# A change to a kernel

A Trainium2 kernel in Tile. Each change is traced through the code before it is run; then its result is given, and at the end why.

## The inputs

From the reference program:

~~~python
D_MODEL = 1024
BATCH = 1
SEQ = 1024
DEPTH = 1
CHUNK = 64
D_SHORT = D_MODEL
D_CONF = D_MODEL
SHORT_K = 3
CONF_K = 31
D_FF = -(-8 * D_MODEL // (3 * 256)) * 256
N_MOD = 6
EPS = 1e-6
LN_EPS = 1e-5
SPLITS = (D_SHORT, 2 * D_SHORT, 3 * D_SHORT,
          3 * D_SHORT + D_CONF, 3 * D_SHORT + 2 * D_CONF,
          3 * D_SHORT + 2 * D_CONF + D_MODEL)
D_IN = 3 * D_SHORT + 2 * D_CONF + 2 * D_MODEL
kernel_name = 'hybrid_shortconv_conformer_gated_block'
_drawn_inputs = setup_inputs
def setup_inputs(seed: int = 0) -> dict:
    key = jax.random.key(seed)
    ks = jax.random.split(key, 20)
    n = jax.random.normal
    d = D_MODEL
    return {
        'x': n(ks[0], (BATCH, SEQ, d), jnp.float32),
        'c': n(ks[1], (BATCH, d), jnp.float32),
        'w_ada': n(ks[2], (DEPTH, d, N_MOD * d), jnp.float32) * (0.5 * d ** -0.5),
        'b_ada': n(ks[3], (DEPTH, N_MOD * d), jnp.float32) * 0.02,
        'norm_mix_g': 1.0 + 0.05 * n(ks[4], (DEPTH, d), jnp.float32),
        'w_in': n(ks[5], (DEPTH, d, D_IN), jnp.float32) * d ** -0.5,
        'conv_short_w': n(ks[6], (DEPTH, SHORT_K, D_SHORT), jnp.float32) * SHORT_K ** -0.5,
        'w_short_out': n(ks[7], (DEPTH, D_SHORT, d), jnp.float32) * D_SHORT ** -0.5,
        'conv_conf_w': n(ks[8], (DEPTH, CONF_K, D_CONF), jnp.float32) * CONF_K ** -0.5,
        'conv_conf_b': n(ks[9], (DEPTH, D_CONF), jnp.float32) * 0.02,
        'conf_ln_g': 1.0 + 0.05 * n(ks[10], (DEPTH, D_CONF), jnp.float32),
        'conf_ln_b': n(ks[11], (DEPTH, D_CONF), jnp.float32) * 0.02,
        'w_conf_out': n(ks[12], (DEPTH, D_CONF, d), jnp.float32) * D_CONF ** -0.5,
        'w_o': n(ks[13], (DEPTH, d, d), jnp.float32) * d ** -0.5,
        'norm_ffn_g': 1.0 + 0.05 * n(ks[14], (DEPTH, d), jnp.float32),
        'w_ffn_in': n(ks[15], (DEPTH, d, 2 * D_FF), jnp.float32) * d ** -0.5,
        'w_ffn_out': n(ks[16], (DEPTH, D_FF, d), jnp.float32) * D_FF ** -0.5,
        'final_norm_g': 1.0 + 0.05 * n(ks[17], (d,), jnp.float32),
    }
def setup_inputs(seed=0):
    import zlib
    import numpy as np
    out = dict(_drawn_inputs(seed))
    spreads = {}
    factors = {'norm_mix_g': 3.012,
     'conv_conf_b': 25.169,
     'conf_ln_g': 46.514,
     'conf_ln_b': 64.0,
     'norm_ffn_g': 4.231}
    for name, (base, spread) in spreads.items():
        noise = np.random.default_rng([zlib.crc32(name.encode()), seed]).standard_normal(out[name].shape)
        drawn = base * np.exp(spread * noise) if base else spread * noise
        out[name] = __import__('jax').numpy.asarray(drawn.astype(out[name].dtype))
    for name, factor in factors.items():
        out[name] = (out[name] * factor).astype(out[name].dtype)
    return out
~~~

## The kernel

This version passes the check below. Parts that the changes do not touch are left out, as marked.

~~~python
from contextlib import ExitStack
import numpy as np
import concourse.bass as bass
import concourse.tile as tile
from concourse import mybir
from concourse._compat import with_exitstack
F32 = mybir.dt.float32
F32R = mybir.dt.float32r
AF = mybir.ActivationFunctionType
ALU = mybir.AluOpType
P = 128
D = 1024
T = 1024
H = 512
KC = D // P
DFF = 2816
FC = DFF // P
SK = 3
CK = 31
EPS = 1e-6
LN_EPS = 1e-5
V_GMIX, V_GFFN, V_GFIN, V_LNG, V_LNB, V_CB = (8 * i for i in range(6))
V_SW = 48
V_CW = V_SW + SK * KC
V_ADA = V_CW + CK * KC
NV = V_ADA + 48
ADA_ORDER = [b for k in range(KC) for b in (8 + k, k)] + list(range(16, 48))
# ... lines 28 to 35 stand in the diff
PRODUCTS = "1265734"
# ... lines 37 to 45 stand in the diff
        return ctx.enter_context(tc.tile_pool(name=name, bufs=bufs, **kw))
    def open_pool(name, bufs, stack=None, **kw):
        p = tc.tile_pool(name=name, bufs=bufs, reuse_waits="tile", **kw)
        return p, (stack.enter_context(p) if stack else p.__enter__())
    def close(*pools):
        for p, _ in reversed(pools):
            p.__exit__(None, None, None)
    cp = pool("const", 1)
    fill = pool("fill", 1)
    tp = pool("t", 58)
    rawp = pool("raw", 3)
    whp = pool("wh", 3)
# ... lines 58 to 67 stand in the diff
        return tp.tile([P, H], dt, tag="t", name=name)
    def s_tile(name, dt=F32):
        return hl_tile(name, dt)
    def g_tile(name):
        return gsp.tile([P, H], F32, tag="gs", name=name)
    def f32(t):
        return t.bitcast(F32)
    halves = (slice(0, H), slice(H, T))
    nc.gpsimd.memset(fill.tile([P, FILL], F32, name="fill"), 0.0)
    vec = cp.tile([P, NV], F32, name="vec")
    cs = cp.tile([P, D], F32, name="cs")
    ones = cp.tile([P, P], F32, name="ones")
    nc.vector.memset(ones, 1.0)
    eps1 = cp.tile([P, 1], F32, name="eps1")
    nc.vector.memset(eps1, EPS)
    eps2 = cp.tile([P, 1], F32, name="eps2")
    nc.vector.memset(eps2, LN_EPS)
# ... lines 85 to 95 stand in the diff
    def load(src, n=1024):
        raw = raw_tile(n)
        nc.sync.dma_start(raw, src)
        return raw
    def weights(src, n=1024, after=(), lo_engine=nc.vector):
        return split_w(load(src, n), n, after, lo_engine)
    def split_w(raw, n, after=(), lo_engine=nc.vector):
        wh = whp.tile([P, 1024], F32R, tag="wh", name="wh")[:, :n]
        wl = wlp.tile([P, 1024], F32R, tag="wl", name="wl")[:, :n]
        with ExitStack() as order:
            for ins in after:
                order.enter_context(tc.issue_after(ins))
# ... lines 108 to 118 stand in the diff
        fetch(ahead + 1)
        return ready.pop(0)
    def fetch(n):
        while plan and len(ready) < n:
            unit = plan.pop(0)
            ready.append(unit() if callable(unit) else weights(*unit))
    def modulation(i, raw=None):
        b = ADA_ORDER[i]
        if raw is None:
            raw = load(ada[i])
        else:
            nc.sync.dma_start(raw, ada[i])
        nc.vector.tensor_tensor_reduce(
            out=raw, in0=raw, in1=cs, scale=1.0, scalar=col(V_ADA, b),
            op0=ALU.mult, op1=ALU.add, accum_out=modc(b),
        )
    def affine(dst, k, sc, g):
        nc.vector.scalar_tensor_tensor(
            out=dst[:, k : k + 1], in0=modc(sc + k), scalar=1.0, in1=col(g, k),
            op0=ALU.add, op1=ALU.mult,
        )
    def mm3(outs, wsl, w, xs, first, last, again=False):
        wh, wl = w[0][:, wsl], w[1][:, wsl]
        for ps, (xh, xl) in zip(outs, xs):
            nc.tensor.matmul(ps, wh, xh, start=first, stop=False, skip_group_check=again)
            nc.tensor.matmul(ps, wh, xl, start=False, stop=False, skip_group_check=again)
        for ps, (xh, _) in zip(outs, xs):
            mm3.ins = nc.tensor.matmul(ps, wl, xh, start=False, stop=last, skip_group_check=again).ins
    def col_block(w, act, hs, name):
        outs = [ps_tile(f"{name}{h}") for h in hs]
# ... lines 149 to 159 stand in the diff
        nc.scalar.activation(t, ss, AF.Ln, bias=eps)
        exp = nc.scalar.activation(r, t, AF.Exp, scale=-0.5)
        return ss, eps, r, t, exp.ins
    def rstd_end(ss, eps, r, t, exp):
        nc.vector.scalar_tensor_tensor(out=t, in0=r, scalar=-0.5, in1=r, op0=ALU.mult, op1=ALU.mult)
        nc.vector.scalar_tensor_tensor(out=t, in0=ss, scalar=eps, in1=t, op0=ALU.add, op1=ALU.mult)
        nc.vector.scalar_tensor_tensor(out=r, in0=t, scalar=1.5, in1=r, op0=ALU.add, op1=ALU.mult)
        return r
    def rstd(*args):
        return rstd_end(*rstd_start(*args))
    def load_ln(ins):
        with tc.issue_after(ins):
            nc.scalar.activation(cp.tile([P, 1], F32, name="ln"), ones[:, :1], AF.Ln)
    def modulate(src, r, scale, shift, name):
        begin = nc.vector.scalar_tensor_tensor(out=src, in0=src, scalar=scale, in1=r, op0=ALU.mult, op1=ALU.mult)
        hi, lo = hl_tile(name + "h"), hl_tile(name + "l")
        act = nc.scalar.activation(hi, src, AF.Identity, bias=shift)
# ... lines 177 to 182 stand in the diff
        return [(next_w(), act(k)) for k in range(n)]
    def row_blocks(act, n, name, ops=(), unit=lambda k: next_w()):
        outs = [ps_tile(f"{name}{o}") for o in range(n)]
        ops = list(ops)
        for k in range(KC):
            if k == len(ops):
                xs = act(k)
                ops.append((unit(k), xs))
            if k == KC - 2:
                continue
            for o in range(n):
                for kk in range(KC - 2, KC) if k == KC - 1 else (k,):
                    w, xs = ops[kk]
                    mm3([outs[o]], slice(o * P, o * P + P), w, [xs], kk == 0, kk == KC - 1)
        return outs
    x = {}
    def squares_x(h):
        for k in range(KC):
            x[k, h] = s_tile(f"x{k}{h}")
            nc.sync.dma_start(x[k, h], xT[k, :, halves[h]])
            sq = g_tile("sq")
            nc.scalar.activation(sq, x[k, h], AF.Square, scale=1.0 / 32.0)
            if k == 0:
                acc = sq
            else:
                eng = nc.gpsimd if h else nc.vector
                eng.tensor_tensor(acc, acc, sq, ALU.add)
        return acc
    def norm_start(acc, name, n=H, tile_of=g_tile):
        ss = ps_tile("ss")
# ... lines 213 to 231 stand in the diff
    nc.sync.dma_start(vec, vecs)
    silu = nc.scalar.activation(cs, cs, AF.Silu)
    load_ln(silu.ins)
    def lead_w(k):
        return weights(w_first[k], LEAD * P, modulate.ins[:1], nc.gpsimd if k > X1_AT + 2 else nc.vector)
    def act_x(k, h):
        nonlocal rx_1
        if h == 0:
            with ExitStack() as after:
                if k:
                    after.enter_context(tc.issue_after(modulate.ins[0]))
                for i in range(2 * k, 2 * k + 2):
                    modulation(i, ucp.tile([P, T + CK - 1], F32, tag="uc", name="ada")[:, :D])
            affine(aff1, k, 8, V_GMIX)
        hT[k][h] = modulate(x[k, h], rx_1 if h else rx_0, aff1[:, k : k + 1], modc(k), f"h{k}{h}")
        if h == 0:
            if k == X1_AT:
                rx_1 = squares_x(1)
            elif k == X1_AT + 2:
                with tc.issue_after(mm3.ins), tc.issue_after(modulate.ins[1]):
                    rx_1 = norm_start(rx_1, "rx1")
            elif k == X1_AT + 3:
                with tc.issue_after(modulate.ins[2]):
                    rx_1 = rstd_end(*rx_1)
        return hT[k][h]
    rx_1 = None
    for h in range(2):
# ... lines 259 to 319 stand in the diff
            nc.vector.tensor_tensor(cv[j], cv[j], mu, ALU.subtract)
            for h in range(2):
                sq = g_tile("sq")
                nc.scalar.activation(sq, cv[j][:, halves[h]], AF.Square, scale=1.0 / 32.0)
                if j == 0:
                    sqs[h] = sq
                else:
                    nc.vector.tensor_tensor(sqs[h], sqs[h], sq, ALU.add)
        return sqs
    def ln_rstd(sqs):
        rl = []
        for h in range(2):
            vps = ps_tile("var")
# ... lines 333 to 374 stand in the diff
        nc.scalar.activation(z, z, AF.Silu, bias=col(V_LNB, k), scale=col(V_LNG, k))
        return split(z, s_tile, "zs")
    mg = [[None, None] for _ in range(KC)]
    def join(o, h, g):
        nc.vector.tensor_tensor(g, g, ma[o, h], ALU.add)
        mg[o][h] = split(g, hl_tile, f"mg{o}{h}")
    ops = ()
    for h in range(2):
        yb = row_blocks(lambda k: act_b(k, h), KC, "yb", ops)
        if h == 0:
            ops = first_operands(lambda k: act_b(k, 1))
# ... lines 386 to 392 stand in the diff
                join(o - 4, h, gs[o - 4])
        for o in range(KC - 4, KC):
            join(o, h, gs[o])
    x1 = [None] * KC
    x1_dram = [dram.tile([P, T], F32, name=f"x1_dram{j}") for j in range(KC)]
    def mix(j, h):
        xr = g_tile("xr")
        nc.gpsimd.dma_start(xr, xT[j, :, halves[h]])
        (o,) = col_block(next_w(), mg, (h,), "mix")
        if h == 0:
            x1[j] = ucp.tile([P, T + CK - 1], F32, tag="uc", name=f"x1{j}")[:, :T]
        dst = x1[j][:, halves[h]]
        nc.vector.scalar_tensor_tensor(out=dst, in0=o, scalar=modc(16 + j), in1=xr, op0=ALU.mult, op1=ALU.add)
        nc.gpsimd.dma_start(x1_dram[j][:, halves[h]], dst)
        sq = nc.scalar.activation(xr, dst, AF.Square, scale=1.0 / 32.0)
        if j == KC - 1:
            load_ln(sq.ins)
        if j == 0:
            sums[h] = xr
        else:
            nc.vector.tensor_tensor(sums[h], sums[h], xr, ALU.add)
    def h2_of(k, h, r2, hi_lo=None):
        t = x1[k][:, halves[h]]
        nc.vector.scalar_tensor_tensor(out=t, in0=t, scalar=aff2[:, k : k + 1], in1=r2, op0=ALU.mult, op1=ALU.mult)
        if hi_lo:
            hi, lo = hi_lo
            nc.scalar.activation(hi, t, AF.Identity, bias=modc(24 + k))
            nc.vector.scalar_tensor_tensor(
                out=lo, in0=t, scalar=modc(24 + k), in1=f32(hi), op0=ALU.add, op1=ALU.subtract
# ... lines 422 to 436 stand in the diff
            ts["12"[k // KH]][k % KH] = hl = t_pair(f"h2{k}")
            h2_of(k, 0, r2, hl)
    def norm_2_last(r2):
        r2 = rstd_end(*r2)
        t2 = []
        for k in range(KH):
            h2_of(k, 1, r2)
            b22 = h2_of(k + KH, 1, r2)
            b11, b12 = (x1[k][:, s] for s in halves)
            nc.vector.tensor_tensor(b11, b11, b12, ALU.subtract)
            t2.append(hl_tile("t2", dt=F32))
            minus(t2[k], b11, b22)
            ts["6"][k] = t_pair("t2")
            t_split(t2[k], *ts["6"][k])
        for k in range(KH):
            ts["5"][k] = t_pair("t1")
            t_split(x1[k][:, halves[0]], *ts["5"][k])
        for k in range(KH):
            b12, b22 = x1[k][:, halves[1]], x1[k + KH][:, halves[1]]
            nc.vector.tensor_tensor(b12, b22, b12, ALU.subtract)
            ts["7"][k] = t_pair("t3")
            t_split(b12, *ts["7"][k])
        for k in range(KH):
            ts["3"][k] = t_pair("b22")
            t_split(x1[k + KH][:, halves[1]], *ts["3"][k])
        b21 = [x1[k + KH][:, halves[0]] for k in range(KH)]
        for k in range(KH):
            minus(b21[k], t2[k], b21[k])
# ... lines 465 to 511 stand in the diff
    in_order = [(d, m) for d in range(2) for m in "12"] + [(d, m) for d in range(2) for m in PRODUCTS[2:]]
    in_order += [(d, m) for d in range(2, N_IN) for m in PRODUCTS]
    plan += [in_units[d][m] for d, m in in_order]
    ha = {}
    in_banks = [{} for _ in range(N_IN)]
    def in_tile(d, m):
        if m == "1" or (m == "6" if d == 0 else m == "5" and d > 1):
            return g_tile("g" + m)
        return hl_tile("g" + m, dt=F32) if d == 0 else gip.tile([P, H], F32, tag="g", name="g" + m)
    def in_evac(d):
        def evac(p, m, ps):
            f = 2 * d + p
            if m in "165":
                ha[f, m] = t = in_tile(d, m)
                nc.scalar.copy(t, ps)
            elif m == "2":
                nc.vector.tensor_tensor(ha[f, "1"], ps, ha[f, "1"], ALU.add)
            elif m == "7":
                t = ha[f, "5"]
                nc.vector.tensor_tensor(t, ps, t, ALU.add)
                nc.scalar.activation(t, t, AF.Silu, scale=-1.0)
            elif m == "3":
                t = ha[f, "6"]
                nc.vector.tensor_tensor(t, ps, t, ALU.add)
                nc.vector.tensor_tensor(t, t, ha[f, "5"], ALU.mult)
            else:
                t = gip.tile([P, H], F32, tag="g", name="g4")
                nc.scalar.activation(t, ps, AF.Silu, scale=-1.0)
                nc.vector.tensor_tensor(t, t, ha[f, "1"], ALU.mult)
                ha[f, "4"] = t
        return evac
# ... lines 543 to 548 left out
    def hid_set(d):
        (b11, b12), (b21, b22) = ((ha[2 * d + p, "4"], ha[2 * d + p, "6"]) for p in range(2))
# ... lines 551 to 555 left out
        store((d, "1"), b11)
        store((d, "2"), b21)
        t2 = gip.tile([P, H], F32, tag="g", name="t2")
        nc.vector.tensor_tensor(b11, b11, b12, ALU.subtract)
        minus(t2, b11, b22)
        store((d, "6"), t2)
        store((d, "5"), b11)
        nc.vector.tensor_tensor(b12, b22, b12, ALU.subtract)
        store((d, "7"), b12)
        store((d, "3"), b22)
        minus(b21, t2, b21)
        store((d, "4"), b21)
    def t_load(key):
        hl = t_pair("t")
        for t, s in zip(hl, halves):
            nc.gpsimd.dma_start(t, hid_dram[key][:, s])
        return hl
    to = {}
    def group_load(g, m):
        to[g, m] = [t_load((g * GROUP + i, m)) for i in range(GROUP)]
    def in_product(d, m):
        product(in_banks[d], m, ts[m], in_evac(d))
        if d == N_IN - 1:
            group_load(0, m)
    def norm_2_start():
        nonlocal r2
        r2 = norm_start(sums[1], "r2")
    r2 = None
    product(in_banks[0], "1", ts["1"], in_evac(0), norm_2_start)
    for d, m in in_order[1:4]:
        in_product(d, m)
    norm_2_last(r2)
    close(*phase_1)
    raws.append(open_pool("raw_a", 1, side="right", stack=ctx)[1])
    x1ap = open_pool("x1a", 2, side="right", stack=ctx)[1]
    phase_2 = [open_pool("gi", 7), open_pool("stage", 3, side="right")]
    gip, stagep = (p for _, p in phase_2)
    for d, m in in_order[4:]:
        in_product(d, m)
        if m == PRODUCTS[-1]:
            if 2 <= d < 6:
                for i in range(40 + 2 * (d - 2), 42 + 2 * (d - 2)):
                    modulation(i, x1ap.tile([P, T], F32, tag="x1", name="ada"))
# ... lines 599 to 609 left out
    def out_evac(d):
        def evac(p, m, ps):
            low = m in "574"
            j = 2 * d + p + 4 * low
            dst = x1[j][:, halves[m in "6537"]]
            nc.vector.scalar_tensor_tensor(
                out=dst, in0=ps, scalar=ng2[:, j : j + 1] if low else modc(40 + j), in1=dst, op0=ALU.mult, op1=ALU.add
            )
# ... lines 618 to 620 left out
    for g in range(GROUPS):
        for d in range(2):
            units = dual_units([w_fo[g, d, m] for m in range(4)], n)
            plan += [units[m] for m in PRODUCTS]
    for g in range(GROUPS):
        for d in range(2):
            banks = {}
# ... lines 628 to 646 left out
        return hl_tile(name, dt=F32)
    def on_pool(i, j):
        return i < LAST or j in POOL_LAST
    def piece_out(i, j):
        at, n = PIECES[i]
        h, off = at // H, at % H
        o = ps_tile("y")[:, :n]
        for f in range(REST, FC):
            xs = tuple(t[:, off : off + n] for t in hid[f, h])
            c0 = (j % 4) * P
            mm3([o], slice(c0, c0 + P), ws[f, j // 4], [xs], f == REST, f == FC - 1)
        dst = x1[j][:, at : at + n]
        evac = nc.vector.scalar_tensor_tensor(out=dst, in0=o, scalar=modc(40 + j), in1=dst, op0=ALU.mult, op1=ALU.add)
        piece_out.ins = evac.ins
# ... lines 661 to 670 left out
    def piece_scale(i, rf):
        at, n = PIECES[i]
        m = H // n
        for j in range(0, KC, m):
            ys = wide_tile("y") if m > 1 else x1[j][:, at : at + n]
            ys = ys.rearrange("p (m n) -> p m n", n=n)
            for d in range(m):
                y, src = ys[:, d], x1[j + d][:, at : at + n]
# ... lines 679 to 687 left out
    for i in range(len(PIECES)):
        acc, sqs = sqs[0] if i else None, []
# ... lines 690 to 705 left out
def _cols(w, blocks):
    w = w.reshape(KC, P, -1, P).transpose(2, 1, 0, 3)
    return np.ascontiguousarray(w[blocks]).reshape(len(blocks), P, KC * P)
def _duals(w, rows, ks):
    w = w.reshape(w.shape[0] // P, P, -1, P)
    n = len(rows[0]) // 2
    return np.stack([
        w[list(k)][:, :, list(r)].reshape(len(k), P, n, 2, P).transpose(2, 1, 3, 0, 4).reshape(n, P, -1)
        for r in rows for k in ks
    ], axis=1)
def kernel(**inputs):
# ... lines 717 to 719 left out
    x = i["x"].reshape(T, D)
    vecs = np.concatenate(
        [_chunks(i[n].reshape(-1)) for n in ("norm_mix_g", "norm_ffn_g", "final_norm_g", "conf_ln_g", "conf_ln_b",
                                             "conv_conf_b", "conv_short_w", "conv_conf_w", "b_ada")],
        axis=1,
    )
    w_in = i["w_in"][0]
    j = list(range(KC))
# ... lines 728 to 735 stand in the diff
        "c": i["c"],
# ... lines 737 to 744 stand in the diff
        "w_fo": np.stack([_duals(w_fo, [range(4), range(4, 8)], [range(f, f + 2 * GROUP, 2), range(f + 1, f + 2 * GROUP, 2)])
                          for f in range(0, REST, 2 * GROUP)]),
        "w_last": w_fo[REST * P :].reshape(-1, 2, P, 2, H).transpose(0, 3, 2, 1, 4).reshape(-1, 2, P, 1024),
    }
    nc = bacc.Bacc("TRN2", target_bir_lowering=False, num_devices=1, dynamic_dma_scratch_size=4096)
    feeds, args = {}, []
    for name, a in arrays.items():
        feeds[f"in_{name}"] = np.ascontiguousarray(a)
        args.append(nc.dram_tensor(f"in_{name}", a.shape, F32, kind="ExternalInput").ap())
    args.append(nc.dram_tensor("outT", (KC, P, T), F32, kind="ExternalOutput").ap())
    with tile.TileContext(nc) as tc:
        block_kernel(tc, *args)
    r = run_bass_kernel_spmd(nc, [feeds], core_ids=[0])
    out = r.results[0]["outT"]
    return np.ascontiguousarray(out.reshape(D, T).T).reshape(1, T, D)
~~~

## The check

Each version is built for the chip and then run in the instruction-level simulator with its race detector on. The run must end, and the outputs must be finite and agree with the reference within bounds. A version can fail by a data race, a semaphore race, a deadlock, NaN or inf, wrong values, a read of memory that it has not written, or a refusal by the build. The simulator fills memory that was never written with NaN and refuses most reads of bytes that still belong to an earlier tile. Tile gives a tile its slot at its first write; tiles of one tag take their slots in the order in which the code first writes them, while other ready work may be reordered; a deadlock over slots is found when the kernel is built.

## Change 1, to the kernel above

~~~diff
--- before.py
+++ after.py
@@ -28,8 +28,12 @@
 LEAD = 7
 X1_AT = 2
 AHEAD = 2
-EARLY = 6
-RL_AT = 2
+PAIRS = [
+    ("u", 3), ("p", 0), ("u", 4), ("p", 1), ("u", 5), ("q", 0), ("u", 6), ("p", 2), ("u", 7), ("p", 3),
+    ("q", 2), ("p", 4), ("p", 5), ("p", 6), ("q", 4), ("p", 7), ("q", 6), ("g", ("b", 2), ("b", 3)),
+    ("g", ("b", 4), ("b", 5)), ("g", ("b", 6), ("b", 7)), ("g", ("a", 0), ("a", 1)), ("g", ("a", 2), ("a", 3)),
+    ("g", ("a", 4), ("a", 5)), ("g", ("a", 6), ("a", 7)),
+]
 NORM_AT = 2
 LAG = 2
 POOL_LAST = (0, 3, 5)
@@ -37,9 +41,9 @@
 GROUP, GROUPS = 3, 3
 REST = 2 * GROUP * GROUPS
 PIECES = [(0, 512), (512, 256), (768, 256)]
-FILL = 392
+FILL = 264
 @with_exitstack
-def block_kernel(ctx: ExitStack, tc: tile.TileContext, xT, c, vecs, ada, w_first, w_cols,
+def block_kernel(ctx: ExitStack, tc: tile.TileContext, xT, c, vecs, ada, w_first, w_plain, w_duals,
                  w_short, w_conf, w_o, w_fi, w_fo, w_last, outT):
     nc = tc.nc
     def pool(name, bufs, **kw):
@@ -58,10 +62,10 @@
     wlp = pool("wl", 3)
     psp = pool("ps", 8, space=bass.MemoryType.PSUM)
     dram = pool("scratch", 1, space=bass.MemoryType.DRAM)
-    phase_0 = [open_pool("pc", 2, side="right")]
     gsp = pool("gs", 6)
     phase_1 = [open_pool("uc", 9)]
-    pcp, ucp = (p for _, p in phase_0 + phase_1)
+    ucp = phase_1[0][1]
+    rawbp = pool("raw_b", 2, side="right")
     def ps_tile(name):
         return psp.tile([P, H], F32, tag="ps", name=name)
     def hl_tile(name, dt=F32R):
@@ -85,11 +89,12 @@
     mod = cp.tile([P, 48], F32, name="mod")
     aff1 = cp.tile([P, KC], F32, name="aff1")
     aff2 = cp.tile([P, KC], F32, name="aff2")
+    wsum = cp.tile([P, CK // 2 * KC], F32, name="wsum")
     def col(base, k):
         return vec[:, base + k : base + k + 1]
     def modc(i):
         return mod[:, i : i + 1]
-    raws = [rawp]
+    raws = [rawp] * 3 + [rawbp] * 2
     def raw_tile(n=1024):
         raws.append(raws.pop(0))
         return raws[-1].tile([P, 1024], F32, tag="raw", name="raw")[:, :n]
@@ -108,11 +113,33 @@
             nc.scalar.copy(wh, raw)
             lo_engine.tensor_tensor(wl, raw, f32(wh), ALU.subtract)
         return wh, wl
-    n_lead = (KC - LEAD // 2) * 2 + 3 * KC + KC - 1
+    def dual_units(mats, n, early=False, eng=nc.vector):
+        a = {}
+        def get(*blocks):
+            for b in blocks:
+                a[b] = load(mats[("11", "12", "21", "22").index(b)], n)
+        def unit(m):
+            if early:
+                get(*{"1": ("11",), "2": ("12",), "6": ("21", "22", "11"), "3": ("12",), "4": ("22",)}.get(m, ()))
+            elif m == "1":
+                get("11", "12", "21", "22")
+            if m in "12":
+                return split_w(a["1" + m], n, (), eng)
+            if m == "6":
+                a["s1"] = a["22"] if early else raw_tile(n)
+                eng.tensor_tensor(a["s1"], a["21"], a["22"], ALU.add)
+                eng.tensor_tensor(a["21"], a["21"], a["11"], ALU.add)
+                eng.tensor_tensor(a["11"], a["11"], a["s1"], ALU.add)
+            elif m == "3":
+                eng.tensor_tensor(a["12"], a["12"], a["11"], ALU.add)
+            return split_w(a[{"6": "11", "5": "s1", "7": "21", "3": "12", "4": "22"}[m]], n, (), eng)
+        return {m: (lambda m=m: unit(m)) for m in PRODUCTS}
     plan = [(w_first[k], LEAD * P) for k in range(KC)]
-    plan += [(w_cols[i], 1024) for i in range(n_lead)]
-    plan += [(w_short[k], 1024) for _ in range(2) for k in range(KC)]
-    plan += [(w_cols[n_lead + i], 1024) for i in range(KC)]
+    plan += [(w_plain[0], 1024)]
+    for d in range(len(PAIRS) // 2):
+        units = dual_units([w_duals[d, m] for m in range(4)], 1024, eng=nc.gpsimd)
+        plan += [units[m] for m in PRODUCTS]
+    plan += [(w_short[k], 1024, (), nc.gpsimd) for k in range(KC)]
     plan += [(w[k], 1024) for w in (w_conf, w_o) for _ in range(2) for k in range(KC)]
     ready = []
     def next_w(ahead=AHEAD):
@@ -149,11 +176,33 @@
         for k in range(KC):
             mm3(outs, slice(k * P, k * P + P), w, [act[k][h] for h in hs], k == 0, k == KC - 1)
         return outs
+    def product(banks, m, t, evac=None, between=None):
+        w = next_w()
+        b = {"1": "x", "6": "x", "7": "x", "4": "x", "2": "y", "5": "z", "3": "z"}[m]
+        n = len(t)
+        for p in range(2):
+            if m in "125":
+                banks[b, p] = ps_tile(b)
+            ps = banks[b, p]
+            for k in range(n):
+                c0 = (p * n + k) * P
+                mm3([ps], slice(c0, c0 + P), w, [t[k]], m in "125" and k == 0, k == n - 1, m in "6734")
+            if evac:
+                evac(p, m, ps)
+            if between and p == 0:
+                between()
     def split(src, tile_of, name):
         hi, lo = tile_of(name + "h", dt=F32R), tile_of(name + "l", dt=F32R)
         nc.scalar.copy(hi, src)
         split.ins = nc.vector.tensor_tensor(lo, src, f32(hi), ALU.subtract).ins
         return hi, lo
+    def t_pair(name):
+        return hl_tile(name + "h"), hl_tile(name + "l")
+    def t_split(src, hi, lo):
+        nc.scalar.copy(hi, src)
+        nc.vector.tensor_tensor(lo, src, f32(hi), ALU.subtract)
+    def minus(out, a, b):
+        nc.vector.scalar_tensor_tensor(out=out, in0=a, scalar=-1.0, in1=b, op0=ALU.mult, op1=ALU.subtract)
     def rstd_start(ss, eps, name, n=H, tile_of=g_tile):
         r, t = tile_of(name + "r")[:, :n], tile_of(name + "t")[:, :n]
         ss = ss[:, :n]
@@ -177,6 +226,7 @@
         last = nc.vector.scalar_tensor_tensor(
             out=lo, in0=src, scalar=shift, in1=f32(hi), op0=ALU.add, op1=ALU.subtract
         )
+        nc.scalar.activation(src, src, AF.Identity, bias=shift)
         modulate.ins = begin.ins, act.ins, last.ins
         return hi, lo
     def first_operands(act, n=2):
@@ -213,19 +263,23 @@
         nc.tensor.matmul(ss[:, :n], ones, acc, start=True, stop=True)
         return rstd_start(ss, eps1, name, n, tile_of)
     u = []
-    gb_dram = dram.tile([KC, 2, P, H], F32, name="gb_dram")
+    gate_dram = {(b, j): dram.tile([P, T], F32, name=f"gate_{b}{j}") for b in "ab" for j in range(KC)}
+    def uc_tile(name, n=T + CK - 1, dt=F32):
+        return ucp.tile([P, T + CK - 1], dt, tag="uc", name=name)[:, :n]
+    def u_tile(j):
+        t = uc_tile(f"u{j}")
+        nc.gpsimd.memset(t[:, : CK - 1], 0.0)
+        return t
     def glu(j, h, gl, vc):
         if h == 0:
-            t = ucp.tile([P, T + CK - 1], F32, tag="uc", name=f"u{j}")
-            nc.gpsimd.memset(t[:, : CK - 1], 0.0)
-            u.append(t)
+            u.append(u_tile(j))
         sig = g_tile("sig")
         nc.scalar.activation(sig, gl, AF.Sigmoid)
         nc.vector.tensor_tensor(u[j][:, CK - 1 + h * H : CK - 1 + (h + 1) * H], vc, sig, ALU.mult)
-    def gate_b(j, h, gb):
+    def gate(b, j, h, ps):
         sig = g_tile("sig")
-        nc.scalar.activation(sig, gb, AF.Sigmoid)
-        nc.scalar.dma_start(gb_dram[j, h], sig)
+        nc.scalar.activation(sig, ps, AF.Sigmoid)
+        nc.scalar.dma_start(gate_dram[b, j][:, halves[h]], sig)
     hT = [[None, None] for _ in range(KC)]
     rx_0 = rstd_end(*norm_start(squares_x(0), "rx0"))
     nc.sync.dma_start(cs, c.to_broadcast([P, D]))
@@ -259,61 +313,154 @@
         lead = row_blocks(lambda k: act_x(k, h), LEAD, "lead", **({} if h else {"unit": lead_w}))
         for j in range(LEAD // 2):
             glu(j, h, lead[2 * j], lead[2 * j + 1])
-        gate_b(0, h, lead[-1])
-    def next_cols(name):
-        return col_block(next_w(), hT, (0, 1), name)
-    for j in range(LEAD // 2, KC):
-        gl = next_cols("gl")
-        vc = next_cols("vc")
+        gate("b", 0, h, lead[-1])
+    KH = KC // 2
+    th = {m: [None] * KH for m in PRODUCTS}
+    t2 = []
+    for k in range(KH):
+        (b11, b12), (b21, b22) = ((x[i, 0], x[i, 1]) for i in (k, k + KH))
+        th["1"][k], th["2"][k], th["3"][k] = hT[k][0], hT[k + KH][0], hT[k + KH][1]
+        nc.vector.tensor_tensor(b11, b11, b12, ALU.subtract)
+        t2 = hl_tile("t2", dt=F32)
+        minus(t2, b11, b22)
+        th["6"][k] = t_pair("t2")
+        t_split(t2, *th["6"][k])
+        minus(b21, t2, b21)
+        nc.vector.tensor_tensor(b12, b22, b12, ALU.subtract)
+    for h, ps in enumerate(col_block(next_w(), hT, (0, 1), "gb")):
+        gate("b", 1, h, ps)
+    for m, i, h in (("5", 0, 0), ("7", 0, 1), ("4", KH, 0)):
+        for k in range(KH):
+            th[m][k] = t_pair("t")
+            t_split(x[k + i, h], *th[m][k])
+    sc = [None] * KC
+    q_dram = {}
+    def q_store(j):
         for h in range(2):
-            glu(j, h, gl[h], vc[h])
-    q = {}
-    for j in range(KC):
-        cc = next_cols("cc")
-        vs = next_cols("vs")
-        p = pcp.tile([P, T + SK - 1], F32, tag="pc", name="p")
-        nc.gpsimd.memset(p[:, : SK - 1], 0.0)
-        for h in range(2):
-            c_sb = g_tile("c_sb")
-            nc.scalar.copy(c_sb, cc[h])
-            nc.vector.tensor_tensor(p[:, SK - 1 + h * H : SK - 1 + (h + 1) * H], vs[h], c_sb, ALU.mult)
-        bs = next_cols("bs")
-        for h in range(2):
-            cv = s_tile(f"q{j}{h}")
-            for s in range(SK):
-                src = p[:, h * H + s : h * H + s + H]
-                wt = col(V_SW + s * KC, j)
-                if s == 0:
-                    nc.vector.tensor_scalar(cv, src, wt, None, ALU.mult)
+            s = uc_tile("qs", T, F32R)
+            nc.scalar.copy(s[:, :H], sc[j][:, halves[h]])
+            nc.gpsimd.tensor_tensor(s[:, H:], sc[j][:, halves[h]], f32(s[:, :H]), ALU.subtract)
+            q_dram[j, h] = dram.tile([P, T], F32, name=f"q{j}{h}")
+            nc.sync.dma_start(q_dram[j, h], f32(s))
+    def short_conv(j, p):
+        sc[j] = uc_tile(f"sc{j}", T)
+        nc.scalar.activation(sc[j], p[:, :T], AF.Copy, scale=col(V_SW, j))
+        for s in range(1, SK):
+            nc.vector.scalar_tensor_tensor(
+                out=sc[j], in0=p[:, s : s + T], scalar=col(V_SW + s * KC, j), in1=sc[j], op0=ALU.mult, op1=ALU.add
+            )
+    def plus(out, ps, b):
+        nc.vector.tensor_tensor(out, ps, b, ALU.add)
+    def minus_times(out, a, b):
+        nc.vector.scalar_tensor_tensor(out=out, in0=a, scalar=-1.0, in1=b, op0=ALU.mult, op1=ALU.mult)
+    def win_evac(pairs):
+        st = [{} for _ in pairs]
+        def start(e, kind, j):
+            if kind == "u":
+                u.append(u_tile(j))
+                e["b"] = [u[j][:, CK - 1 + h * H : CK - 1 + (h + 1) * H] for h in range(2)]
+            elif kind == "p":
+                e["p"] = uc_tile(f"p{j}", T + SK - 1)
+                nc.gpsimd.memset(e["p"][:, : SK - 1], 0.0)
+                e["b"] = [e["p"][:, SK - 1 + h * H : SK - 1 + (h + 1) * H] for h in range(2)]
+            elif kind == "g":
+                e["t"] = [uc_tile("sig", T) for _ in range(2)]
+                e["b"], e["c"] = ([t[:, s] for s in halves] for t in e["t"])
+        def evac(i, m, ps):
+            kind, j, *rest = pairs[i]
+            e = st[i]
+            if m == "1":
+                start(e, kind, j)
+                if kind == "q":
+                    e["b"] = [g_tile("m")]
+            if m == "6" and kind == "q":
+                e["b"].append(g_tile("v"))
+            if m in "16":
+                nc.scalar.copy(e["b"][m == "6"], ps)
+            elif m in "23":
+                h = m == "3"
+                b = e["b"][h]
+                plus(b, ps, b)
+                if kind == "u" and h:
+                    nc.vector.tensor_tensor(b, b, e["z"], ALU.mult)
+                elif kind == "p" and h:
+                    minus_times(b, e["z"], b)
+                elif kind == "q":
+                    nc.vector.tensor_tensor(sc[j][:, halves[h]], b, sc[j][:, halves[h]], ALU.mult)
+                elif kind == "g":
+                    nc.scalar.activation(b, b, AF.Sigmoid)
+            elif m == "5":
+                e["z"] = e["c"][1] if kind == "g" else g_tile("z")
+                nc.scalar.copy(e["z"], ps)
+            elif m == "7":
+                plus(e["z"], ps, e["z"])
+                if kind in "ug":
+                    nc.scalar.activation(e["z"], e["z"], AF.Sigmoid, scale=-1.0)
+                elif kind == "q":
+                    minus_times(sc[j + 1][:, halves[1]], e["z"], sc[j + 1][:, halves[1]])
+            else:
+                if kind in "ug":
+                    sig = e["c"][0] if kind == "g" else g_tile("sig")
+                    nc.scalar.activation(sig, ps, AF.Sigmoid, scale=-1.0)
+                if kind == "u":
+                    nc.vector.tensor_tensor(e["b"][0], e["b"][0], sig, ALU.mult)
+                elif kind == "p":
+                    minus_times(e["b"][0], ps, e["b"][0])
+                    short_conv(j, e["p"])
+                elif kind == "q":
+                    minus_times(sc[j + 1][:, halves[0]], ps, sc[j + 1][:, halves[0]])
+                    for i in range(2):
+                        q_store(j + i)
                 else:
-                    nc.vector.scalar_tensor_tensor(out=cv, in0=src, scalar=wt, in1=cv, op0=ALU.mult, op1=ALU.add)
-            nc.vector.tensor_tensor(cv, bs[h], cv, ALU.mult)
-            q[j, h] = cv
-    for j in range(1, KC):
-        gb = next_cols("gb")
-        for h in range(2):
-            gate_b(j, h, gb[h])
+                    for g, t in zip((j, *rest), e["t"]):
+                        nc.scalar.dma_start(gate_dram[g], t)
+        return evac
+    qT = [[None, None] for _ in range(KC)]
+    def q_load(j, h):
+        qT[j][h] = t_pair(f"q{j}{h}")
+        for t, s in zip(qT[j][h], halves):
+            nc.sync.dma_start(f32(t), q_dram[j, h][:, s])
+    taps = vec[:, V_CW : V_CW + CK // 2 * 2 * KC].rearrange("p (j two k) -> p j two k", two=2, k=KC)
+    nc.vector.tensor_tensor(wsum.rearrange("p (j k) -> p j k", k=KC), taps[:, :, 0], taps[:, :, 1], ALU.add)
+    cv_dram = [dram.tile([P, T], F32, name=f"cv{j}") for j in range(KC)]
+    NE = (T + CK - 1) // 2
+    def conv(j):
+        eo = u[j].rearrange("p (n two) -> p n two", two=2)
+        ev, od = eo[:, :, 0], eo[:, :, 1]
+        diff = uc_tile(f"eo{j}")
+        d, e = diff[:, :NE], diff[:, NE : 2 * NE - 1]
+        nc.vector.tensor_tensor(d, ev, od, ALU.subtract)
+        nc.vector.tensor_tensor(e, ev[:, 1:], od[:, : NE - 1], ALU.subtract)
+        a0, a1 = ps_tile("c0"), ps_tile("c1")
+        def tap(out, src, s, wt, acc):
+            nc.vector.scalar_tensor_tensor(
+                out=out, in0=src[:, s : s + H], scalar=wt, in1=acc, op0=ALU.mult, op1=ALU.add
+            )
+        nc.scalar.activation(a0, od[:, :H], AF.Copy, scale=wsum[:, j : j + 1])
+        for s in range(1, CK // 2 + 1):
+            last = s == CK // 2
+            tap(a0, od, s, col(V_CW + 2 * s * KC, j) if last else wsum[:, s * KC + j : s * KC + j + 1], a0)
+        for s in range(CK // 2):
+            tap(a1, e, s, col(V_CW + (2 * s + 1) * KC, j), a1 if s else a0)
+        for s in range(CK // 2 + 1):
+            tap(a0, d, s, col(V_CW + 2 * s * KC, j), a0)
+        for i, a in enumerate((a0, a1)):
+            nc.scalar.activation(eo[:, : H, i], a, AF.Identity, bias=col(V_CB, j))
+        nc.scalar.dma_start(cv_dram[j], u[j][:, :T])
     cv = []
-    def conv(j):
-        a = ucp.tile([P, T + CK - 1], F32, tag="uc", name=f"cv{j}")[:, :T]
-        nc.vector.tensor_scalar(a, u[j][:, :T], col(V_CW, j), col(V_CB, j), ALU.mult, ALU.add)
-        for s in range(1, CK):
-            nc.vector.scalar_tensor_tensor(
-                out=a, in0=u[j][:, s : s + T], scalar=col(V_CW + s * KC, j), in1=a, op0=ALU.mult, op1=ALU.add
-            )
-        cv.append(a)
     def ln_mean():
-        tot = pcp.tile([P, T + SK - 1], F32, tag="pc", name="tot")[:, :T]
-        nc.vector.tensor_tensor(tot, cv[0], cv[1], ALU.add)
-        for j in range(2, KC):
-            nc.vector.tensor_tensor(tot, tot, cv[j], ALU.add)
+        tot = uc_tile("tot", T)
+        for j in range(KC):
+            cv.append(uc_tile(f"cv{j}", T))
+            nc.sync.dma_start(cv[j], cv_dram[j])
+            if j:
+                nc.vector.tensor_tensor(tot, tot if j > 1 else cv[0], cv[j], ALU.add)
         nc.vector.tensor_scalar(tot, tot, 1.0 / D, None, ALU.mult)
-        mu = pcp.tile([P, T + SK - 1], F32, tag="pc", name="mu")[:, :T]
         for h in range(2):
             mps = ps_tile("mu")
             nc.tensor.matmul(mps, ones, tot[:, halves[h]], start=True, stop=True)
-            nc.scalar.copy(mu[:, halves[h]], mps)
-        return mu
+            nc.scalar.copy(tot[:, halves[h]], mps)
+        return tot
     def ln_squares():
         sqs = [None, None]
         for j in range(KC):
@@ -333,42 +480,29 @@
             nc.tensor.matmul(vps, ones, sqs[h], start=True, stop=True)
             rl.append(rstd(vps, eps2, f"rl{h}"))
         return rl
-    for j in range(EARLY):
+    n_duals = len(PAIRS) // 2
+    for d in range(n_duals):
+        banks, evac = {}, win_evac(PAIRS[2 * d : 2 * d + 2])
+        for i, m in enumerate(PRODUCTS):
+            product(banks, m, th[m], evac)
+            if d == n_duals - 1:
+                for n in range(4 * i, min(4 * i + 4, 2 * KC)):
+                    q_load(n // 2, n % 2)
+    for j in range(KC):
         conv(j)
-    ma = {}
-    ops = ()
-    begun = []
-    def act_a(k, h):
-        xs = split(q[k, h], s_tile, "qs")
-        begun.append(split.ins)
-        return xs
-    for h in range(2):
-        ya = row_blocks(lambda k: act_a(k, h), KC, "ya", ops)
-        if h == 0:
-            ops = first_operands(lambda k: act_a(k, 1))
-        for o in range(KC):
-            ma[o, h] = s_tile(f"ma{o}{h}")
-            nc.scalar.copy(ma[o, h], ya[o])
-        if h == 0:
-            with tc.issue_after(begun[0]):
-                for j in range(EARLY, KC):
-                    conv(j)
     mu = ln_mean()
     sqs = ln_squares()
+    ma = {}
+    rl = None
     for j in range(KC):
-        ga = next_cols("ga")
-        for h in range(2):
-            sig = g_tile("sig")
-            nc.scalar.activation(sig, ga[h], AF.Sigmoid)
-            nc.vector.tensor_tensor(ma[j, h], ma[j, h], sig, ALU.mult)
-        if j == RL_AT:
+        for h, ps in enumerate(col_block(next_w(), qT, (0, 1), "ya")):
+            ga = g_tile("ga")
+            nc.gpsimd.dma_start(ga, gate_dram["a", j][:, halves[h]])
+            ma[j, h] = s_tile(f"ma{j}{h}")
+            nc.vector.tensor_tensor(ma[j, h], ps, ga, ALU.mult)
+        if j == 5:
             rl = ln_rstd(sqs)
-        for i in range(16 + 4 * j, min(20 + 4 * j, 40)):
-            modulation(i)
-    for k in range(KC):
-        affine(aff2, k, 32, V_GFFN)
-    close(*phase_0)
-    raws[:] = [rawp] * 3 + [open_pool("raw_b", 2, side="right", stack=ctx)[1]] * 2
+        modulation(16 + j)
     def act_b(k, h):
         z = cv[k][:, halves[h]]
         nc.vector.tensor_tensor(z, z, rl[h], ALU.mult)
@@ -386,7 +520,7 @@
         gs = []
         for o in range(KC):
             g = g_tile("gb")
-            nc.gpsimd.dma_start(g, gb_dram[o, h])
+            nc.gpsimd.dma_start(g, gate_dram["b", o][:, halves[h]])
             nc.vector.tensor_tensor(g, yb[o], g, ALU.mult)
             gs.append(g)
             if o >= 4:
@@ -422,15 +556,7 @@
             )
         nc.scalar.activation(t, t, AF.Identity, bias=modc(24 + k))
         return t
-    def t_pair(name):
-        return hl_tile(name + "h"), hl_tile(name + "l")
-    def t_split(src, hi, lo):
-        nc.scalar.copy(hi, src)
-        nc.vector.tensor_tensor(lo, src, f32(hi), ALU.subtract)
-    def minus(out, a, b):
-        nc.vector.scalar_tensor_tensor(out=out, in0=a, scalar=-1.0, in1=b, op0=ALU.mult, op1=ALU.subtract)
     ts = {m: [None] * (KC // 2) for m in PRODUCTS}
-    KH = KC // 2
     def norm_2_first():
         r2 = rstd_end(*norm_start(sums[0], "r2"))
         for k in range(KC):
@@ -465,47 +591,16 @@
         for k in range(KH):
             ts["4"][k] = t_pair("t4")
             t_split(b21[k], *ts["4"][k])
-    def dual_units(mats, n, early=False):
-        a = {}
-        def get(*blocks):
-            for b in blocks:
-                a[b] = load(mats[("11", "12", "21", "22").index(b)], n)
-        def unit(m):
-            if early:
-                get(*{"1": ("11",), "2": ("12",), "6": ("21", "22", "11"), "3": ("12",), "4": ("22",)}.get(m, ()))
-            elif m == "1":
-                get("11", "12", "21", "22")
-            if m in "12":
-                return split_w(a["1" + m], n)
-            if m == "6":
-                a["s1"] = a["22"] if early else raw_tile(n)
-                nc.vector.tensor_tensor(a["s1"], a["21"], a["22"], ALU.add)
-                nc.vector.tensor_tensor(a["21"], a["21"], a["11"], ALU.add)
-                nc.vector.tensor_tensor(a["11"], a["11"], a["s1"], ALU.add)
-            elif m == "3":
-                nc.vector.tensor_tensor(a["12"], a["12"], a["11"], ALU.add)
-            return split_w(a[{"6": "11", "5": "s1", "7": "21", "3": "12", "4": "22"}[m]], n)
-        return {m: (lambda m=m: unit(m)) for m in PRODUCTS}
-    def product(banks, m, t, evac=None, between=None):
-        w = next_w()
-        b = {"1": "x", "6": "x", "7": "x", "4": "x", "2": "y", "5": "z", "3": "z"}[m]
-        n = len(t)
-        for p in range(2):
-            if m in "125":
-                banks[b, p] = ps_tile(b)
-            ps = banks[b, p]
-            for k in range(n):
-                c0 = (p * n + k) * P
-                mm3([ps], slice(c0, c0 + P), w, [t[k]], m in "125" and k == 0, k == n - 1, m in "6734")
-            if evac:
-                evac(p, m, ps)
-            if between and p == 0:
-                between()
     sums = {}
     for h in range(2):
         for j in range(KC):
             mix(j, h)
-            if h == 1 and j == 0:
+            if h == 0:
+                modulation(24 + 2 * j)
+                modulation(25 + 2 * j)
+            elif j == 0:
+                for k in range(KC):
+                    affine(aff2, k, 32, V_GFFN)
                 norm_2_first()
     N_IN = FC // 2
     in_units = [dual_units([w_fi[d, m] for m in range(4)], 1024, d < 2) for d in range(N_IN)]
@@ -728,8 +823,9 @@
     bs, cc, vs, vc, gl, ga, gb = ([8 * n + m for m in j] for n in range(7))
     n = LEAD // 2
     lead = [b for m in j[:n] for b in (gl[m], vc[m])] + gb[:1]
-    order = [b for m in j[n:] for b in (gl[m], vc[m])]
-    order += [b for m in j for b in (cc[m], vs[m], bs[m])] + gb[1:] + ga
+    at = {"u": lambda m: (vc[m], gl[m]), "p": lambda m: (cc[m], vs[m]), "q": lambda m: (bs[m], bs[m + 1]),
+          "g": lambda *gs: [(ga if b == "a" else gb)[m] for b, m in gs]}
+    pairs = [at[kind](*a) for kind, *a in PAIRS]
     w_fi, w_fo = i["w_ffn_in"][0], i["w_ffn_out"][0]
     arrays = {
         "xT": x.T.reshape(KC, P, T),
@@ -737,8 +833,9 @@
         "vecs": vecs,
         "ada": i["w_ada"][0].reshape(D, 48, P).transpose(1, 2, 0)[ADA_ORDER],
         "w_first": w_in.reshape(KC, P, -1, P)[:, :, lead].reshape(KC, P, LEAD * P),
-        "w_cols": _cols(w_in, order),
-        "w_short": i["w_short_out"][0].reshape(KC, P, D),
+        "w_plain": _cols(w_in, gb[1:2]),
+        "w_duals": _duals(w_in, list(zip(*pairs)), [range(KC // 2), range(KC // 2, KC)]),
+        "w_short": _cols(i["w_short_out"][0], j),
         "w_conf": i["w_conf_out"][0].reshape(KC, P, D),
         "w_o": _cols(i["w_o"][0], j),
         "w_fi": _duals(w_fi, [[FC + f for f in range(FC)], list(range(FC))], [range(KC // 2), range(KC // 2, KC)]),
~~~

### Trace

1. The hunks, in order.
 - Constants: `EARLY` and `RL_AT` go, a 24-entry `PAIRS` list comes in, and `FILL` falls from 392 to 264. The arguments become `w_plain` and `w_duals`.
 - Pools: `pc` (2 slots) goes and `raw_b` (2 slots, right side) opens early. `open_pool("uc", 9)` is an unaltered context line.
 - `wsum` ([P,120]) is new, and `raws` becomes five entries over two pools.
 - `dual_units`, `product`, `t_pair`, `t_split` and `minus` move up, and the plan is rebuilt.
 - `modulate` gains a third activation that writes `src`.
 - `gate_dram`, `uc_tile` and `u_tile` come in. All `uc_tile` results share tag `uc`.
 - `th` operands, `short_conv`, `q_store`, `win_evac`, `q_load` and a new `conv` (PSUM accumulators `c0`, `c1`) come in.
 - `ln_mean` reloads `cv` from DRAM. The dual loop runs 12 times, then `conv(j)`.
 - `ya` uses `col_block` over `qT`. `modulation` calls and `affine(aff2…)` move into the mix loop.
 - Host arrays follow the new order.

2. SBUF space. `pc` held 2 tiles of 1026 floats, 8208 bytes. `raw_b` holds 2 of 1024 floats, 8192 bytes, now open from the start. `wsum` adds 480 bytes and `FILL` drops 128 floats, 512 bytes. The net for these is slightly negative, so the early phase does not grow.

3. `modulate`: does the new write race with `lo`? `lo` reads `src` as `in0` on VectorE and the new `nc.scalar.activation(src, src, AF.Identity, bias=shift)` overwrites it afterwards. Tile tracks that write-after-read and emits the wait. The result is h in fp32, which the `th` code needs in `x[k, h]`. It closes.

4. Strassen-type operands. `b11 - b12` goes into `x[k,0]`, t2 = -(b11-b12) - b22 = b12 - b11 - b22, then b21 := -t2 - b21, then b12 := b22 - b12. These match the signs in the FFN version: `minus` gives -a-b in both. The products read `th["1"]`, `["2"]`, `["3"]` straight from `hT`, which are splits of the same values. Both `minus` uses of t2 precede its last reader. No misuse shows.

5. `t` slots. After the lead, 32 `hT` and 16 `x` tiles make 48. The four k trips each add a `t2` pair (8 in all) and one transient `t2`, giving about 57 of 58. The b22 tiles `x[k+4,1]` are last read in that loop, and `hT[k][1]` for k<4 is last read by the `gb` block, so slots return before the next 24 tiles fill up. It closes.

6. `conv` arithmetic. NE = 1054/2 = 527. `od` at s=15 reads 15..526, in range; `d` has 527 elements and s=15 ends at 527; `e` has 526 and s=14 ends at 526. The even output is Σ(w[2i]+w[2i+1])od + w30·od[15] + Σw[2i](ev-od), and the odd output is the common part plus Σw[2i+1](ev[n+i+1]-od[n+i]). Both are correct, and a1's first tap reads a0 before the `d` taps alter it. Each `tap` has one PSUM input, `acc`, which the Trainium skill's PSUM page allows for VectorE (at most one tensor input from PSUM). The data writes to PSUM are fp32.

7. GpSimd operands. `q_store` subtracts on `nc.gpsimd` from `sc` and `s`, both SBUF. `dual_units` with `eng=nc.gpsimd` works on raw tiles in SBUF. None touches PSUM.

8. Which slots does tag `uc` need through the dual loop? The pool has 9. A `u[j]` is read by `conv(j)`, and the only calls are `for j in range(KC): conv(j)`, placed after `for d in range(n_duals)`. So every `u` keeps its slot until its `conv`.
 - After the lead: u0, u1, u2, 3 slots (the `ada` tiles are transient).
 - d=0, ("u",3),("p",0): u3 and p0 make 5. At m="4" `short_conv` writes sc0, 6; p0 frees. Left: u0–u3, sc0 = 5.
 - d=1, ("u",4),("p",1): u4, p1, sc1 reach 8; p1 frees. Left 7.
 - d=2, ("u",5),("q",0): u5 makes 8. `q_store` writes four `qs` tiles in turn, the first two through the ninth slot; each frees after its DMA, and sc0 and sc1 end. Left: u0–u5 = 6.
 - d=3, ("u",6),("p",2): u6 7, p2 8, sc2 9; p2 frees. Left: u0–u6, sc2 = 8.
 - d=4, ("u",7),("p",3): at m="1", p=0, `u_tile(7)` takes the ninth slot. All nine are now u0–u7 and sc2.

9. Can p3 get a slot? At m="1", p=1, `start` does `e["p"] = uc_tile(f"p{j}", T + SK - 1)` and `nc.gpsimd.memset(e["p"][:, : SK - 1], 0.0)`, a first write needing a tenth slot.
 - Does sc2 end earlier? Its readers are in ("q",2), first pair of d=5, and `q_store(2)` there. That q needs sc3's turn in `short_conv` first in tag order (`sc3` is made from p3), and its `q_store` tiles also follow p3. So sc2 waits on p3.
 - Can a `conv` run ahead to free a `u`? `conv(0)` first writes `diff = uc_tile(f"eo{j}")`, also tag `uc`. Tiles of one tag are first written in code order, so that `diff` comes after p3. The taps over `d` and `e` and the final DMA of u0 depend on it. Reordering other ready work does not help.
 - Every one of the nine holders therefore waits on an instruction behind p3's slot, and p3 waits on a holder.

10. The rest, briefly. Even past d=4 the `g` pairs ask for two `sig` tiles apiece beside eight `u` tiles, so the same shortage recurs. PSUM banks x, y, z take 6 of 8 per d and return at m="4", "2", "3". `ln_mean` with `tot` and eight `cv` needs exactly 9, after the `u` tiles have gone.

11. Weighing: the arithmetic, operands and space checks found no fault. The `uc` cycle at d=4 holds on every schedule, since it follows from code order of first writes and from lifetimes alone, and it is found when the kernel is built, ahead of any run. The forecast is a slot deadlock on `uc`.

Verdict before the run: it deadlocks (chance of passing: 4 in 100).

### Result

The version deadlocked.

~~~text
DeadlockException: Deadlock detected!
Tile q01h_3818 (needed by I-3820, InstDMACopy from kernel.py::422) is waiting for a slot of tag 't' of pool 't' (bufs=58); all of that tag's slots are held by h00h_185, h00l_186, h10h_225, h10l_226, h20h_265, h20l_266, h30h_344, h30l_345, h40h_384, h40l_385, h41h_715, h41l_716, h50h_430, h50l_431, h51h_748, h51l_749, h60h_473, h60l_474, h61h_781, h61l_782, h70h_492, h70l_493, h71h_793, h71l_794, q00h_3814, q00l_3815, t2h_867, t2h_876, t2h_885, t2h_894, t2l_868, t2l_877, t2l_886, t2l_895, th_1000, th_1004, th_960, th_964, th_968, th_972, th_976, th_980, th_984, th_988, th_992, th_996, tl_1001,  [cut]
Tile p3_2048 (needed by I-2049, InstMemset from kernel.py::364) is waiting for a slot of tag 'uc' of pool 'uc' (bufs=9); all of that tag's slots are held by sc2_2007, u0_545, u1_550, u2_555, u3_1038, u4_1282, u5_1526, u6_1788, u7_2032.
Tile raw_2426 (needed by I-2427, InstDMACopy from kernel.py::103) is waiting for a slot of tag 'raw' (without tag= or offset=, a tile's tag is its name) of pool 'raw_b' (bufs=2); all of that tag's slots are held by raw_2181, raw_2183.
Tile wh_2187 (needed by I-2189, InstTensorCopy from kernel.py::113) is waiting for a slot of tag 'wh' (without tag= or offset=, a tile's tag is its name) of pool 'wh' (bufs=3); all of that tag's slots are held by wh_2015, wh_2083, wh_2148.
Tile raw_2424 (needed by I-2425, InstDMACopy from kernel.py::103) is waiting for a slot of tag 'raw' (without tag= or offset=, a tile's tag is its name) of pool 'raw' (bufs=3); all of that tag's slots are held by raw_2179, raw_2185, raw_2255.
If the tiles on a line above must be live at the same time, raise bufs= for their tag or give some of them another tag.
  line 852, in kernel: with tile.TileContext(nc) as tc:
~~~

## Trying a fix

Steps 8 and 9 found this fault: the message's `p3_2048` waits on tag `uc` (bufs=9), held by `sc2_2007` and `u0_545` to `u7_2032`. A repair must run `conv` between the dual passes, so that each `u` ends early; step 10's `g` shortage goes too.

~~~diff
--- before.py
+++ after.py
@@ -489,6 +489,6 @@
                 for n in range(4 * i, min(4 * i + 4, 2 * KC)):
                     q_load(n // 2, n % 2)
-    for j in range(KC):
-        conv(j)
+        if d < KC:
+            conv(d)
     mu = ln_mean()
     sqs = ln_squares()
~~~

`conv(d)` finds `u[d]` complete and ends it. In code order `uc` peaks at 7 through the dual loop, at d=1, 2, 4 and 5, with `diff` and one `qs` at a time counted; `ln_mean` then needs exactly 9. New risk: `c0` and `c1` join six product banks, 8 of 8 in PSUM. The 't' line should clear, since each early product of d=11 frees the eight tiles its loads take. A hidden race or value fault remains possible. Chance of passing: 85 in 100.

The patched version passed the check.

The pass confirms the cause: the cycle is cured with the pool still at nine (no run on a chip). The patch keeps the whole change, but the next pass's `ps` tiles now follow `c0` and `c1` in first-write order. "A repair must run `conv` between the dual passes" is too strong: a conv could also stand inside a pass, and the message itself offers more slots or another tag, if SBUF has the room. `conv(0)` alone before d=0 would not do: p3 would take the ninth slot beside u1 to u7 and sc2, and sc3 would have none. The forecast's peaks and its separate effect on 't' were not measured alone.

## Why change 1 failed

The deciding rule is the first-write order of a tag, stated with the check: a tile written later in the code cannot take a slot ahead of an earlier one, even when its work would free a slot for the earlier one. Before the change, `p` had the pool `pc`. The nine `uc` slots then sufficed for eight u tiles and one conv output, and each conv released its u.

On a chip. The build stops while the instructions are being ordered, so no program exists and nothing reaches a chip.

The trace in hindsight. The forecast was right, and steps 8 and 9 decided it. Three details are false. Step 1 calls the new write in `modulate` a third activation; it is the second, after the one that writes `hi`. Step 1 also has the `modulation` calls move into the mix loop, but `modulation(16 + j)` stays in the `ya` loop. Step 4 says "Both `minus` uses of t2 precede its last reader", but `minus(b21, t2, b21)` is itself the last reader. The result settles the doubt whether a conv written after the loop could run early: it could not. Step 9 did not name the second bar, that `c0` and `c1` stood behind the products' tiles in tag `ps`. Step 10's later `sig` shortage was never reached in the failing version; in the patched version every u has ended by d=7, before the first `g` pair at d=8.

To carry over. When a change moves further tile kinds into a shared tag, list its holders at each first write. Then check whether the work that frees them needs a tile of the same tag that the code writes later.
